# A change to a kernel

A Trainium2 kernel in raw Bass. Each change is traced through the code before it is run; then its result is given, and at the end why.

## The inputs

From the reference program:

~~~python
D_MODEL = 1024
BATCH = 1
SEQ = 1024
DEPTH = 1
N_HEADS = 8
HEAD_DIM = 64
N_KV_HEADS = 2
GROUP = N_HEADS // N_KV_HEADS
ATTN_WIDTH = N_HEADS * HEAD_DIM
KV_WIDTH = 2 * N_KV_HEADS * HEAD_DIM
N_NSA_BRANCHES = 3
CMP_BLOCK = 32
CMP_STRIDE = 16
CMP_HIDDEN = 64
SEL_BLOCK = 64
SEL_TOP_N = 16
WINDOW = 512
Q_BLOCK = 128
POOL_GROUPS = 4
POOL_GROUP_DIM = 128
POOL_WIDTH = POOL_GROUPS * POOL_GROUP_DIM
POOL_WINDOWS = (2, 4, 8, 16)
N_MIXERS = 2
D_FF = 4 * D_MODEL
IN_WIDTH = ATTN_WIDTH + N_NSA_BRANCHES * KV_WIDTH + N_NSA_BRANCHES * N_HEADS + POOL_WIDTH + N_MIXERS * D_MODEL
EPS = 1e-6
NEG = -1e30
FORCE = 1e6
kernel_name = "nsa_pool_gated_hybrid"
_drawn_inputs = setup_inputs
def setup_inputs(seed: int = 0) -> dict:
    key = jax.random.key(seed)
    ks = jax.random.split(key, 16)
    def nrm(k, shape, fan_in):
        return jax.random.normal(k, shape, jnp.float32) * (fan_in ** -0.5)
    def gain(k, shape):
        return 1.0 + 0.02 * jax.random.normal(k, shape, jnp.float32)
    return {
        "x": jax.random.normal(ks[0], (BATCH, SEQ, D_MODEL), jnp.float32),
        "norm1_g": gain(ks[1], (DEPTH, D_MODEL)),
        "w_in": nrm(ks[2], (DEPTH, D_MODEL, IN_WIDTH), D_MODEL),
        "cmp_pe": 0.02 * jax.random.normal(ks[3], (DEPTH, 2, CMP_BLOCK, HEAD_DIM), jnp.float32),
        "cmp_w1": nrm(ks[4], (DEPTH, 2, CMP_BLOCK, HEAD_DIM, CMP_HIDDEN), CMP_BLOCK * HEAD_DIM),
        "cmp_w2": nrm(ks[5], (DEPTH, 2, CMP_HIDDEN, HEAD_DIM), CMP_HIDDEN),
        "w_attn_proj": nrm(ks[6], (DEPTH, ATTN_WIDTH, D_MODEL), ATTN_WIDTH),
        "w_pool": nrm(ks[7], (DEPTH, POOL_GROUPS, POOL_GROUP_DIM, POOL_GROUP_DIM), POOL_GROUP_DIM),
        "pool_scale": gain(ks[8], (DEPTH, POOL_WIDTH)),
        "w_pool_proj": nrm(ks[9], (DEPTH, POOL_WIDTH, D_MODEL), POOL_WIDTH),
        "w_out": nrm(ks[10], (DEPTH, D_MODEL, D_MODEL), D_MODEL),
        "norm2_g": gain(ks[11], (DEPTH, D_MODEL)),
        "w_ff1": nrm(ks[12], (DEPTH, D_MODEL, D_FF), D_MODEL),
        "w_ff2": nrm(ks[13], (DEPTH, D_FF, D_MODEL), D_FF),
        "final_g": gain(ks[14], (D_MODEL,)),
    }
def setup_inputs(seed=0):
    import zlib
    import numpy as np
    out = dict(_drawn_inputs(seed))
    spreads = {}
    factors = {'norm1_g': 4.742,
     'cmp_pe': 200.0,
     'pool_scale': 18.338,
     'norm2_g': 13.312,
     'final_g': 23.653}
    for name, (base, spread) in spreads.items():
        noise = np.random.default_rng([zlib.crc32(name.encode()), seed]).standard_normal(out[name].shape)
        drawn = base * np.exp(spread * noise) if base else spread * noise
        out[name] = __import__('jax').numpy.asarray(drawn.astype(out[name].dtype))
    for name, factor in factors.items():
        out[name] = (out[name] * factor).astype(out[name].dtype)
    return out
~~~

## The kernel

This version passes the check below. Parts that the changes do not touch are left out, as marked.

~~~python
import concourse.bass as bass
from concourse import mybir
from contextlib import ExitStack
def hybrid_trunk(nc, x, norm1_g, w_in, cmp_pe, cmp_w1, cmp_w2, w_attn_proj, w_pool, pool_scale,
                 w_pool_proj, w_out, norm2_g, w_ff1, w_ff2, final_g, out):
    f32 = mybir.dt.float32
    f32r = mybir.dt.float32r
    ALU = mybir.AluOpType
    ACT = mybir.ActivationFunctionType
    P = 128
    S, D = x.shape[1], x.shape[2]
    KT = D // P
    TT = S // P
    HALF = 512
# ... lines 15 to 36 left out
    PAIRS = FF // (2 * P)
    RP = 2
    ROUNDS = PAIRS // RP
    I_B11, I_B21, I_T2, I_T1, I_T3, I_B22, I_T4, N_PROD = 0, 1, 2, 3, 4, 5, 6, 7
    QUADS = KT // 4
    SETS = RP + QUADS
    ITEMS = SETS * N_PROD
    DONE_ROUND = RP * N_PROD + QUADS * 2 * N_PROD
    COPIES = 3 * RP + 8 * QUADS
    SUMS = 3 * RP + 6 * QUADS
# ... lines 47 to 57 left out
    with ctx:
# ... lines 59 to 194 left out
        for part in range(2):
            for j in range(HK):
                for name in ("A11", "A12", "A22", "S1", "S2", "S3", "S4"):
                    if j < HK - 1 or name in ("A11", "S3"):
                        home = free_tiles.pop(0)
                    elif name in ("A12", "S1", "S2"):
# ... lines 201 to 204 left out
                    if part and name in ("S1", "S2", "S3", "S4"):
# ... lines 206 to 210 left out
        sums = [[at(f"csum{b}_{e}", [P, HALF], left[b] if e == 0 else spare[b]) for e in range(2)] for b in range(4)]
        t2 = at("t2", [P, HK, P], left[4])
        hid, hid_raw = {}, {}
        for q in range(RP):
            for c, name in enumerate(("A11", "A12", "A22", "S1", "S2", "S3", "S4")):
                for part in range(2):
                    hid[name, q, part] = at(f"h{name}_{q}_{part}", [P, HALF], hid_homes[q][2 * c + part], f32r)
                if name in ("S1", "S2", "S3", "S4"):
# ... lines 219 to 228 left out
        source = {I_B11: b11, I_B21: b21, I_T2: t2[:], I_T1: b11, I_T3: b12, I_B22: b22, I_T4: t2[:]}
# ... lines 230 to 250 left out
        u_done = sem("u_done")
# ... lines 252 to 283 left out
        t_ready, copied, summed = sem("t_ready"), sem("copied"), sem("summed")
# ... lines 285 to 288 left out
        added = [[sem(f"added{b}_{e}") for e in range(2)] for b in range(4)]
# ... lines 290 to 325 left out
        def up_done(p, i):
            return 2 * N5 + DONE_ROUND * (p // RP) + N_PROD * (p % RP) + i + 1
        def down_done(r, d, i, e):
            return 2 * N5 + DONE_ROUND * r + RP * N_PROD + 2 * N_PROD * d + 2 * i + e + 1
        def last_done(c):
            return 2 * N5 + DONE_ROUND * (ROUNDS - 1) + RP * N_PROD + c + 1
# ... lines 332 to 339 left out
        N_LAST = item(ROUNDS - 1, RP * N_PROD)
        def item_done(g):
            r, c = divmod(g, ITEMS)
            k, i = divmod(c, N_PROD)
            return up_done(RP * r + k, i) if k < RP else down_done(r, k - RP, i, 1)
# ... lines 345 to 352 left out
        HID_AT = {I_T2: 0, I_T3: 1, I_B22: 2, I_T4: 3}
        HID_NAME = ("A11", "A22", "A12", "S1")
        HID_LO = ("A11", "A22", "A12", "S2", "S1", "S3", "S4")
# ... lines 356 to 361 left out
        HI_ORDER = [(name, j) for j in range(HK) for name in ("A11", "S3")] + \
                   [(name, j) for j in range(HK) for name in ("A12", "A22", "S1", "S2", "S4")]
        LO_ORDER = [(name, j) for j in range(HK) for name in ("A11", "S3")] + \
                   [(name, j) for j in range(HK) for name in ("A12", "S2", "S1", "S4", "A22")]
        RAW_ORDER = [("S3", j) for j in range(HK)] + [(name, j) for j in range(HK) for name in ("S1", "S2", "S4")]
        PRODUCTS = (("A11", "X"), ("A12", "Z"), ("S2", "X"), ("S1", "Y"), ("S3", "X"), ("S4", "Y"), ("A22", "X"))
        def up_bank(p, which):
            q = p % RP
            return {"X": psU[:, 2 * (p // RP % 2) + q], "Y": psX[:, q], "Z": psX[:, 2 + q]}[which]
        def down_bank(r, d, which, e):
            return {"X": psU[:, 2 * ((r + 1 + d) % 2) + e], "Y": psX[:, e], "Z": psX[:, 2 + e]}[which]
# ... lines 373 to 381 left out
        def _(sp):
# ... lines 383 to 543 left out
            def load_set(n, c):
                r, k = divmod(n, SETS)
                p, d = RP * r + k, k - RP
                half, side = divmod(c, 2)
# ... lines 548 to 554 left out
            def load_down(m, split):
                sp.wait_ge(w_lo, split)
                sp.dma_start(raw_dn[m % 4][:], w_ff2_u[:, HK * (ROUNDS - 1):HK * ROUNDS, m * P:(m + 1) * P]).then_inc(dn_in[m % 4], 16)
            N_SETS = SETS * (ROUNDS - 1) + RP
# ... lines 559 to 563 left out
            for n in range(1, N_SETS):
                past = N5 + N_PROD * (n - 1)
                sp.wait_ge(w_lo, past + I_T1 + 1)
# ... lines 567 to 569 left out
                sp.wait_ge(w_lo, past + I_T3 + 1)
                load_set(n, 1)
                sp.wait_ge(w_lo, past + I_B22 + 1)
                load_set(n, 3)
            for m in range(KT):
                load_down(m, N5 + N_LAST - N_PROD + (I_T3, I_T3, I_T4, I_T4)[m] + 1 if m < 4 else N5 + N_LAST + m - 4 + 1)
# ... lines 576 to 578 left out
            sp.wait_ge(u_done, up_done(PAIRS - 1, N_PROD - 1))
            for b in range(4):
                for e in range(2):
                    sp.wait_ge(added[b][e], 16 * QUADS * (ROUNDS - 1))
# ... lines 583 to 596 left out
        def _(pool):
# ... lines 598 to 661 left out
            for r in range(ROUNDS - 1):
                for d in range(QUADS):
                    for c in range(4):
                        for e in range(2):
                            rows, cols = down_place(d, c, e)
                            if c == 3:
                                pool.wait_ge(copied, copied_down(r, d, 3, e))
# ... lines 669 to 671 left out
                            pool.dma_start(resid[rows, cols], sums[b][e][:], accum_op=ALU.add).then_inc(added[b][e], 16)
        @block.scalar
        def _(act):
            def split_hi(n, slot, raw_count, first=False, used=None):
                act.wait_ge(w_raw[slot], raw_count)
                if not first:
                    act.wait_ge(u_done, 2 * (n - 1) if used is None else used)
                nc.scalar.activation(whi[:, slot], wraw[:, slot], ACT.Copy).then_inc(w_hi, 1)
# ... lines 680 to 689 left out
            def h_high(t):
                act.wait_ge(xt_ready, t + 1)
                for q in range(2):
                    nc.scalar.activation(ahi[:, 4 * q:4 * q + 4, t * P:(t + 1) * P],
                                         turn_bank(t, q).rearrange("p (k t) -> p k t", k=4), ACT.Copy).then_inc(h_hi, 1)
# ... lines 695 to 718 left out
            def evac_proj(n, slot, col, reuse=None):
                act.wait_ge(u_done, 2 * n + 1)
                if reuse is not None:
                    act.wait_ge(st_proj[slot], reuse)
                nc.scalar.activation(stage[:, slot, 0:HALF], psU[:, proj_bank(n, 0)], ACT.Copy, scale=qscale[:, col]).then_inc(ev[0], 1)
            act.wait_ge(consts, 2)
            act.wait_ge(xs_ready, TT)
            def late_half_of_bias():
                act.wait_ge(misc, M_BIAS)
                nc.scalar.activation(cbh[:], psX[HD:P, (M_BIAS - 1) % 4, 0:4], ACT.Copy).then_inc(half_b, 1)
            def late_half_of(b):
                s = (M_KHID, M_VHID)[b]
                act.wait_ge(misc, s)
                nc.scalar.activation(cz[:], psX[HD:P, (s - 1) % 4, 0:P], ACT.Copy).then_inc(half_b, 1)
# ... lines 733 to 735 left out
            def value_hi(s, vt, q):
                act.wait_ge(misc, s)
                ps = psX[:, (s - 1) % 4].rearrange("p (t g d) -> p t g d", t=4, g=GROUPS)
                nc.scalar.activation(vt[:, 4 * q:4 * q + 4, :, 0:HD], ps, ACT.Copy).then_inc(v_hi, 1)
            def key_hi(dst, src, s):
                act.wait_ge(s, 32)
                nc.scalar.activation(dst[:], src[:], ACT.Copy).then_inc(k_hi, 1)
            def query_hi(it):
# ... lines 744 to 746 left out
                nc.scalar.activation(qh[:, it % 2], qraw[:, it % 2], ACT.Copy).then_inc(q_hi, 1)
# ... lines 748 to 781 left out
            def prob_hi(B, kind):
# ... lines 783 to 785 left out
                nc.scalar.activation(pth[:, B % 2], psX[:, B % 2], ACT.Copy).then_inc(pt_hi, 1)
            def out_half(it):
# ... lines 788 to 790 left out
                nc.scalar.activation(otmp[:], psX[HD:P, 2], ACT.Copy).then_inc(o_half, 1)
            def gate_hi(q, h):
                act.wait_ge(u_done, 2 * (NZ + q) + h + 1)
# ... lines 794 to 799 left out
                    exponentials(0, r, k)
                if r == 0:
                    gate_hi(0, 0)
            gate_hi(0, 1)
            for it in range(NIT):
                for r in range(GR):
                    if r == 0 and 1 <= it <= Z_STEPS:
                        gate_hi(it, 1)
                    if r == 0 and it == Z_STEPS + 1:
                        gate_hi(it, 0)
                    if r == 0 and it < Z_STEPS:
                        split_hi(NZ + it + 2, (NZ + it) % 2, raw_need(NZ + it + 2))
                    if r == 2 and it < Z_STEPS:
                        gate_hi(it + 1, 0)
                    if r == 1 and it + 2 < NIT:
                        query_hi(it + 2)
                    todo = chunk(it, r)
                    for k in range(max(len(todo), 3)):
                        if k < len(todo):
                            prob_hi(todo[k][0], todo[k][1])
                        if k < 3 and it + 1 < NIT:
                            exponentials(it + 1, r, k)
                out_half(it)
            def part_hi(dst, src):
                nc.scalar.activation(dst, src, ACT.Copy).then_inc(yo_hi, 1)
            split_hi(N3, N3 % 2, raw_need(N3))
            for h in range(2):
                part_hi(yhi[:, :, h * HALF:(h + 1) * HALF], yraw[:, :, h * HALF:(h + 1) * HALF])
            act.wait_ge(o_in[0], 16)
            part_hi(ohi[:, 0:2], oraw[0][:])
            act.wait_ge(o_in[1], 16)
            for h in range(2):
                part_hi(ohi[:, 2:4, h * HALF:(h + 1) * HALF], oraw[1][:, :, h * HALF:(h + 1) * HALF])
            gate_hi(2 * KT - 1, 1)
            act.wait_ge(yo_lo, 5)
            def mixed(m, u):
                act.wait_ge(xr_t, m + 1)
                nc.scalar.activation(xT[:, 0:4, bass.ds(P * m, P)],
                                     psX[:, 2 * u].rearrange("p (k t) -> p k t", k=4), ACT.Copy).then_inc(xT_a, 1)
                for h in range(2):
                    act.wait_ge(c_sum, 2 * m + h + 1)
                    nc.scalar.activation(ahi[:, bass.ds(m, 1), h * HALF:(h + 1) * HALF], ct[:, h:h + 1], ACT.Copy,
                                         scale=0.5).then_inc(c_hi, 1)
            with act.Fori(0, KT // 2) as j:
                for u in range(2):
                    n = N3 + u
                    split_hi(n + 1 + 2 * j, (n + 1) % 2, 32 * j + raw_need(n + 1))
                    mixed(2 * j + u, u)
            def item_hi(g):
                n, i = divmod(g, N_PROD)
                if g < N_LAST:
                    if i in (I_B11, I_B21):
                        act.wait_ge(up_in[2 * i], 16 * (n + 1))
                    if i == I_B22:
                        act.wait_ge(up_in[3], 16 * (n + 1))
                    if i in (I_T1, I_T2, I_T3, I_T4):
                        act.wait_ge(t_ready, 4 * n + {I_T1: 1, I_T2: 2, I_T3: 3, I_T4: 4}[i])
                else:
                    m = g - N_LAST
                    act.wait_ge(dn_in[m % 4], 16 * (m // 4 + 1))
                if g < 2:
                    act.wait_ge(u_done, 2 * (N5 - 1))
                elif g < RING:
                    act.wait_ge(u_done, 2 * N5)
                elif g < N_LAST + RING:
                    act.wait_ge(u_done, item_done(g - RING))
                else:
                    act.wait_ge(u_done, up_done(PAIRS - 1, N_PROD - 1))
                nc.scalar.activation(weights_of(g)[0], raw_of(g), ACT.Copy).then_inc(w_hi, 1)
            def op_high(name, j):
                dst = ops[name, j, 0][:]
                if name in ("S1", "S2", "S4"):
                    act.wait_ge(op_raw, RAW_ORDER.index((name, j)) + 1)
                    nc.scalar.activation(dst, raws[name, j][:], ACT.Copy).then_inc(op_hi, 1)
                elif name == "S3":
                    act.wait_ge(op_raw, RAW_ORDER.index((name, j)) + 1)
                    nc.scalar.activation(dst, raws[name, j][:], ACT.Copy, scale=g2[:, j:j + 1]).then_inc(op_hi, 1)
                else:
                    m, h = {"A11": (j, 0), "A12": (j + HK, 0), "A22": (j + HK, 1)}[name]
                    act.wait_ge(res[h], m + 1)
# ... lines 880 to 885 stand in the diff
            for m in range(KT):
                n = N4 + m
                if m < KT - 1:
                    split_hi(n + 1, (n + 1) % 2, raw_need(n + 1))
                else:
                    item_hi(0)
                    item_hi(1)
                j = m % HK
                if m < HK:
                    op_high("A11", j)
                    act.wait_ge(res[1], m + 1)
                    if j < HK - 1:
                        pre_product(j)
                    op_high("S3", j)
                else:
                    op_high("A12", j)
                    if j == HK - 1:
                        pre_product(j)
                    square_x(m, 0)
                    op_high("A22", j)
                    if j == HK - 1:
                        item_hi(2)
                    for name in ("S1", "S2"):
# ... lines 909 to 924 stand in the diff
                if d:
                    act.wait_ge(added[b][e], 16 * (QUADS * r + d))
                else:
                    act.wait_ge(hid_sum, 4 * (RP * r + e + 1))
                    act.wait_ge(hid_lo, hid_counts(RP * r + e)[0] + 3)
                nc.scalar.activation(sums[b][e][:], down_bank(r, d, which, e), ACT.Copy).then_inc(copied, 1)
            def hidden_hi(p, c):
                t = sums[SUM_TILE[c]][p % RP][:]
                act.wait_ge(relued, 4 * p + c + 1)
                nc.scalar.activation(t, t, ACT.Square).then_inc(squared, 1)
                if c < 3 or p >= PAIRS - RP:
                    if p == 1 and c == 0:
                        act.wait_ge(st_res, 16 * HALVES)
                    act.wait_ge(squared, 4 * p + c + 1)
                    nc.scalar.activation(hid[HID_NAME[c], p % RP, 0][:], t, ACT.Copy).then_inc(hid_hi, 1)
            def hidden_sums_hi(p, names):
                for name in names:
                    act.wait_ge(hid_sum, 4 * p + ("S1", "S2", "S4", "S3").index(name) + 1)
                    nc.scalar.activation(hid[name, p % RP, 0][:], hid_raw[name, p % RP][:], ACT.Copy).then_inc(hid_hi, 1)
            def root2_of():
                for h in range(2):
                    act.wait_ge(ms_done, 2)
                    nc.scalar.activation(inv2[:, h * HALF:(h + 1) * HALF], psU[:, 2 + h], ACT.Sqrt, scale=1.0 / D, bias=epsb[:]).then_inc(root2, 1)
            for r in range(ROUNDS):
                for k in range(SETS if r < ROUNDS - 1 else RP):
                    p, d = RP * r + k, k - RP
# ... lines 951 to 957 stand in the diff
                        if k >= RP and i in COPY_AT:
                            for e in range(2):
                                copy_down(r, d, i, e)
                        if tail:
                            hidden_sums_hi(p - 1, ("S3", "S4"))
# ... lines 963 to 974 stand in the diff
                if t:
                    act.wait_ge(fin_ss, t)
                nc.scalar.activation(sqo[:], fin_bank(t), ACT.Square, accum_out=ssum[:, t:t + 1]).then_inc(fin_ss, 1)
            def root_f(t):
                act.wait_ge(fin_ss, t + 1)
                nc.scalar.activation(msq[:, t:t + 1], ssum[:, t:t + 1], ACT.Sqrt, scale=1.0 / D, bias=epsb[:]).then_inc(fin_rms, 1)
            for m in range(RING, KT):
                item_hi(N_LAST + m)
            for i in range(HALVES):
                if FIN_STEP <= i < FIN_STEP + TT // 2:
                    square_f(i - FIN_STEP)
                    root_f(i - FIN_STEP)
            for t in range(TT // 2, TT):
                square_f(t)
                if t > TT // 2:
                    root_f(t - 1)
            root_f(TT - 1)
        @block.vector
        def _(dve):
            count = [0]
            def link(ins):
                count[0] += 1
                ins.then_inc(chain_v, 1)
                dve.wait_ge(chain_v, count[0])
            def split_lo(n, slot):
                dve.wait_ge(w_hi, n + 1)
                nc.vector.tensor_tensor(wlo[:, slot], wraw[:, slot], whi[:, slot].bitcast(f32), ALU.subtract).then_inc(w_lo, 1)
            def split_lo_gate(n, slot):
                dve.wait_ge(w_hi, n + 1)
                nc.vector.tensor_tensor(whi[:, slot, :, 32:32 + NG], wraw[:, slot, :, 0:NG], whi[:, slot, :, 0:NG].bitcast(f32),
                                        ALU.subtract).then_inc(w_lo, 1)
            def normalize(t):
                dve.wait_ge(rms_ready, t + 1)
                nc.vector.reciprocal(msq[:, t:t + 1], msq[:, t:t + 1]).then_inc(rstd_ready, 1)
                dve.wait_ge(rstd_ready, t + 1)
                xs = xt[:, t, :].rearrange("p (h n) -> p h n", h=2)
                nc.vector.scalar_tensor_tensor(out=xs, in0=xs, scalar=msq[:, t:t + 1], in1=g1b,
                                               op0=ALU.mult, op1=ALU.mult).then_inc(xs_ready, 1)
            def h_low(t):
                for q in range(2):
                    dve.wait_ge(h_hi, 2 * t + q + 1)
                    last = nc.vector.tensor_tensor(alo[:, 4 * q:4 * q + 4, t * P:(t + 1) * P],
                                                   turn_bank(t, q).rearrange("p (k t) -> p k t", k=4),
                                                   ahi[:, 4 * q:4 * q + 4, t * P:(t + 1) * P].bitcast(f32), ALU.subtract)
                last.then_inc(h_lo, 1)
            dve.wait_ge(consts, 2)
            dve.wait_ge(g1_ps, 1)
            for t in range(3):
                normalize(t)
            h_low(0)
            normalize(3)
            h_low(1)
            h_low(2)
            split_lo(0, 0)
            h_low(3)
            normalize(4)
            normalize(5)
            split_lo(1, 1)
            h_low(4)
            normalize(6)
            h_low(5)
            normalize(7)
            h_low(6)
            dve.wait_ge(gain_t, 1)
            nc.vector.tensor_copy(gcol[:], psU[:, 3, 0:KT + 4]).then_inc(gain_ready, 1)
            h_low(7)
            def evac_proj(n, slot, col, reuse=None):
                dve.wait_ge(u_done, 2 * n + 2 if n else 3)
                if reuse is not None:
                    dve.wait_ge(st_proj[slot], reuse)
                nc.vector.tensor_scalar(stage[:, slot, HALF:], psU[:, proj_bank(n, 1)], qscale[:, col], None, ALU.mult).then_inc(ev[1], 1)
            step = [0]
            def wait_misc():
                step[0] += 1
                dve.wait_ge(misc, step[0])
                return psX[:, (step[0] - 1) % 4]
            def pool_mix(k):
                cur, bufs = up[:, k], [tA, tB]
                for d in range(k + 1):
                    nxt = bufs[d % 2]
# ... lines 1055 to 1250 left out
            def mix(n, m, u):
# ... lines 1252 to 1254 left out
                for h in range(2):
                    dve.wait_ge(u_done, 2 * n + h + 1)
# ... lines 1257 to 1282 left out
            def combine(g):
                n, i = divmod(g, N_PROD)
                if g >= N_LAST or i > I_T1:
# ... lines 1286 to 1298 left out
            def op_rawly(name, j):
                m = j + HK
                dst = raws[name, j][:]
                if name == "S3":
                    nc.vector.tensor_tensor(dst, xT[:, j, 0:HALF], xT[:, j, HALF:], ALU.subtract).then_inc(op_raw, 1)
                    return
                if name == "S1":
                    dve.wait_ge(pre_ready, j + 1)
                    src, other, col, op1 = xT[:, m, HALF:], dst, m, ALU.add
                elif name == "S2":
                    dve.wait_ge(op_raw, RAW_ORDER.index(("S1", j)) + 1)
                    src, other, col, op1 = xT[:, j, 0:HALF], raws["S1", j][:], j, ALU.subtract
                else:
                    dve.wait_ge(op_raw, RAW_ORDER.index(("S2", j)) + 1)
                    src, other, col, op1 = xT[:, m, 0:HALF], raws["S2", j][:], m, ALU.add
                nc.vector.scalar_tensor_tensor(out=dst, in0=src, scalar=g2[:, col:col + 1], in1=other,
                                               op0=ALU.mult, op1=op1).then_inc(op_raw, 1)
            def op_low(name, j):
                dve.wait_ge(op_hi, HI_ORDER.index((name, j)) + 1)
                hi, lo = ops[name, j, 0][:].bitcast(f32), ops[name, j, 1][:]
                if name in ("S1", "S2", "S4"):
                    nc.vector.tensor_tensor(lo, raws[name, j][:], hi, ALU.subtract).then_inc(op_lo, 1)
                    return
                if name == "S3":
# ... lines 1323 to 1328 left out
            def residual(m, h):
                n, cols = N4 + m, slice(h * HALF, (h + 1) * HALF)
                dve.wait_ge(u_done, 2 * n + h + 1)
# ... lines 1332 to 1339 left out
            for m in range(KT):
# ... lines 1341 to 1352 left out
                if m < HK:
                    op_rawly("S3", j)
                    dve.wait_ge(op_raw, j + 1)
                    op_low("S3", j)
                    continue
                if j == HK - 1:
                    combine(1)
                op_rawly("S1", j)
                op_rawly("S2", j)
                if j == HK - 1:
                    item_lo(2)
                    combine(2)
                op_rawly("S4", j)
                op_low("S2", j)
                if j == HK - 1:
                    item_lo(3)
                    combine(3)
                op_low("S1", j)
                op_low("S4", j)
                op_low("A22", j)
                add_square(m, 1)
            def norm2_factor(h):
                cols = slice(h * HALF, (h + 1) * HALF)
                dve.wait_ge(root2, h + 1)
                nc.vector.reciprocal(inv2[:, cols], inv2[:, cols]).then_inc(inv_ready, 1)
            SUM_BANK = ("Z", "X", "Y", "X")
            def add_up(p, i):
                c = SUM_AT[i]
                t = sums[SUM_TILE[c]][p % RP][:]
                dve.wait_ge(copied, copied_up(p, (0, 2, 1)[c]))
                dve.wait_ge(u_done, up_done(p, i))
                nc.vector.tensor_tensor(t, up_bank(p, SUM_BANK[c]), t, ALU.add).then_inc(summed, 1)
            def relu(p, c):
                r, q = divmod(p, RP)
                t = sums[SUM_TILE[c]][q][:]
                if not p:
                    dve.wait_ge(inv_ready, 1 + c % 2)
                if c == 3:
                    dve.wait_ge(u_done, up_done(p, I_T4))
                    if r:
                        dve.wait_ge(added[3][q], 16 * QUADS * r)
                    src = up_bank(p, "X")
                else:
                    dve.wait_ge(summed, summed_up(p, c))
                    src = t
                nc.vector.scalar_tensor_tensor(out=t, in0=src, scalar=0.0, in1=inv2[:, tokens(c)], op0=ALU.max,
                                               op1=ALU.mult).then_inc(relued, 1)
            def hidden_lo(p, c):
                name = HID_NAME[c]
                done = hid_counts(p)[0] + c + 1
                dve.wait_ge(hid_hi, done)
                nc.vector.tensor_tensor(hid[name, p % RP, 1][:], sums[SUM_TILE[c]][p % RP][:],
                                        hid[name, p % RP, 0][:].bitcast(f32), ALU.subtract).then_inc(hid_lo, 1)
            def hidden_sums(p, names):
                q = p % RP
                a11, a12, a22, a21 = (sums[b][q][:] for b in range(4))
                s1, s2, s3, s4 = (hid_raw[name, q][:] for name in ("S1", "S2", "S3", "S4"))
                for name in names:
                    if name == "S1":
                        dve.wait_ge(squared, 4 * p + 4)
                        nc.vector.tensor_tensor(s1, a21, a22, ALU.add).then_inc(hid_sum, 1)
                    elif name == "S2":
                        dve.wait_ge(hid_sum, 4 * p + 1)
                        nc.vector.tensor_tensor(s2, a11, s1, ALU.subtract).then_inc(hid_sum, 1)
                    elif name == "S3":
                        nc.vector.tensor_tensor(s3, a11, a21, ALU.subtract).then_inc(hid_sum, 1)
                    else:
                        dve.wait_ge(hid_sum, 4 * p + 2)
                        nc.vector.tensor_tensor(s4, a12, s2, ALU.add).then_inc(hid_sum, 1)
            def hidden_sums_lo(p, names):
                q = p % RP
                for name in names:
                    dve.wait_ge(hid_hi, hid_count(p, name))
                    nc.vector.tensor_tensor(hid[name, q, 1][:], hid_raw[name, q][:], hid[name, q, 0][:].bitcast(f32),
                                            ALU.subtract).then_inc(hid_lo, 1)
            def add_down(r, d, i, e):
                c = SUM_AT[i]
                t = sums[SUM_TILE[c]][e][:]
                dve.wait_ge(copied, copied_down(r, d, (0, 2, 1)[c], e))
                dve.wait_ge(u_done, down_done(r, d, i, e))
                nc.vector.tensor_tensor(t, down_bank(r, d, SUM_BANK[c], e), t, ALU.add).then_inc(summed, 1)
            for r in range(ROUNDS):
                for k in range(SETS if r < ROUNDS - 1 else RP):
# ... lines 1436 to 1461 stand in the diff
                                add_down(r, d, i, e)
# ... lines 1463 to 1479 stand in the diff
            def result(t):
                dve.wait_ge(fin_rms, t + 1)
                nc.vector.reciprocal(msq[:, t:t + 1], msq[:, t:t + 1]).then_inc(fin_r, 1)
                dve.wait_ge(fin_r, t + 1)
                if t >= 2:
                    dve.wait_ge(st_out[t % 2], 16 * (t // 2))
                nc.vector.scalar_tensor_tensor(out=ost[:, t % 2], in0=fin_bank(t), scalar=msq[:, t:t + 1], in1=gfb[:],
                                               op0=ALU.mult, op1=ALU.mult).then_inc(fin_o, 1)
            for m in range(RING, KT):
                item_lo(N_LAST + m)
            for i in range(HALVES):
                m, h = i % KT, i // KT
                cols = slice(h * HALF, (h + 1) * HALF)
                dve.wait_ge(ld_res[i % 4], 16 * (i // 4 + 1))
                dve.wait_ge(u_done, last_done(i))
                nc.vector.tensor_tensor(xF[:, m, cols], psU[:, i % 4], xF[:, m, cols], ALU.add).then_inc(res[h], 1)
                if i == FIN_STEP:
                    dve.wait_ge(gf_in, 16)
                if FIN_STEP <= i < FIN_STEP + TT // 2:
                    result(i - FIN_STEP)
            for t in range(TT // 2, TT):
                if t > TT // 2:
                    result(t - 1)
            result(TT - 1)
        @block.tensor
        def _(pe):
            def three(ps, slot, k, w, hi, lo, cols, start, stop):
                nc.tensor.matmul(ps, whi[:, slot, w], hi[:, k, cols], start=start, stop=False)
                nc.tensor.matmul(ps, whi[:, slot, w], lo[:, k, cols], start=False, stop=False)
                return nc.tensor.matmul(ps, wlo[:, slot, w], hi[:, k, cols], start=False, stop=stop)
            def unit(n, slot, hi, lo, bank, before):
                pe.wait_ge(w_lo, n + 1)
                for h in range(2):
                    part(h, 0, KT, slot, hi, lo, bank, before)
            def part(h, k0, k1, slot, hi, lo, bank, before=None):
                for k in range(k0, k1):
                    if before:
                        before(h, k)
                    last = three(psU[:, bank + h], slot, k, k, hi, lo, slice(h * HALF, (h + 1) * HALF), k == 0, k == KT - 1)
                if k1 == KT:
                    last.then_inc(u_done, 1)
            pe.wait_ge(consts, 1)
            def keep_clock(n):
                for _ in range(n):
                    nc.tensor.matmul(psU[:, 0, 0:P], ident[:], ones[:], start=True, stop=True)
            keep_clock(1)
            pe.wait_ge(g1_in, 16)
            for h in range(2):
                last = nc.tensor.matmul(psU[:, 2 + h], ones[0:1, :], g1row[:, h * HALF:(h + 1) * HALF], start=True, stop=True)
            last.then_inc(g1_ps, 1)
            def turn_x(t):
                pe.wait_ge(xs_ready, t + 1)
                if t >= 2:
                    pe.wait_ge(h_lo, t - 1)
                for k in range(KT):
                    last = nc.tensor.transpose(turn_bank(t, k // 4)[:, (k % 4) * P:(k % 4 + 1) * P], xt[:, t, k * P:(k + 1) * P], ident[:])
                last.then_inc(xt_ready, 1)
            for t, spare in enumerate((5, 2, 6, 6)):
                keep_clock(spare)
                turn_x(t)
            keep_clock(10)
            pe.wait_ge(w_lo, 1)
            pe.wait_ge(h_lo, TT // 2)
            part(0, 0, 2, 0, ahi, alo, 0)
            turn_x(4)
            part(0, 2, 4, 0, ahi, alo, 0)
            turn_x(5)
            part(0, 4, KT, 0, ahi, alo, 0)
            turn_x(6)
            pe.wait_ge(w_lo, 2)
            part(0, 0, 2, 1, ahi, alo, proj_bank(1, 0))
            turn_x(7)
            pe.wait_ge(const_in, 32)
            nc.tensor.transpose(psU[:, 3, 0:KT + 4], grow[:], ident[0:KT + 4, 0:KT + 4]).then_inc(gain_t, 1)
            part(0, 2, KT, 1, ahi, alo, proj_bank(1, 0))
            def proj_before(n, peeled):
                def before(h, k):
                    if k == 0:
                        pe.wait_ge(h_lo, 4 * (h + 1))
                        if peeled >= 2:
# ... lines 1560 to 1563 left out
            def gate_unit(n, slot, before):
                pe.wait_ge(w_lo, n + 1)
                for h in range(2):
# ... lines 1567 to 1572 left out
                    last.then_inc(u_done, 1)
# ... lines 1574 to 1710 left out
            def gates(q, lo, hi):
                n, slot = NZ + q, (NZ + q) % 2
                for h, k in [divmod(c, KT) for c in range(lo, hi)]:
# ... lines 1714 to 1718 left out
                    if k == KT - 1:
                        last.then_inc(u_done, 1)
# ... lines 1721 to 1751 left out
            def mixers(n, slot, m, t_slot, peeled):
# ... lines 1753 to 1767 left out
                def attention_part(h):
# ... lines 1769 to 1772 left out
                    last.then_inc(u_done, 1)
# ... lines 1774 to 1800 left out
            def up_product(p, i):
                name, which = PRODUCTS[i]
                g = item(p // RP, N_PROD * (p % RP) + i)
                hi, lo = weights_of(g)
                ps = up_bank(p, which)
                pe.wait_ge(w_lo, N5 + g + 1)
                r, q = divmod(p, RP)
                if i == 0 and r == 0:
                    pe.wait_ge(res[q], KT - 1)
                elif i == 0:
                    pe.wait_ge(copied, copied_down(r - 1, 0, 3, q))
                elif i == I_B21 and r:
                    pe.wait_ge(summed, summed_down(r - 1, 1, 0, q))
                elif i == I_T2:
                    pe.wait_ge(copied, copied_up(p, 0))
                elif i == I_T1 and r:
                    pe.wait_ge(summed, summed_down(r - 1, 1, 2, q))
                elif i == I_T3:
                    pe.wait_ge(copied, copied_up(p, 1))
                elif i == I_B22:
                    pe.wait_ge(copied, copied_up(p, 2))
                elif i == I_T4:
                    pe.wait_ge(summed, summed_up(p, 1))
                first, more = i in (0, I_B21, I_T1), i in (I_T2, I_T3, I_B22, I_T4)
# ... lines 1825 to 1831 left out
                last.then_inc(u_done, 1)
            def down_product(r, d, i, e):
                name, which = PRODUCTS[i]
                g = item(r, N_PROD * (RP + d) + i)
                hi, lo = weights_of(g)
                ps = down_bank(r, d, which, e)
# ... lines 1838 to 1841 left out
                elif i == 0 and r:
                    pe.wait_ge(copied, copied_down(r - 1, 1, 3, e))
                elif i == 0:
                    pe.wait_ge(root2, 2)
                elif i == I_B21:
                    pe.wait_ge(summed, summed_down(r, 0, 0, e) if d else summed_up(RP * r + e, 0))
                elif i == I_T2:
                    pe.wait_ge(copied, copied_down(r, d, 0, e))
                elif i == I_T1:
                    pe.wait_ge(summed, summed_down(r, 0, 2, e) if d else summed_up(RP * r + e, 2))
                elif i == I_T3:
                    pe.wait_ge(copied, copied_down(r, d, 1, e))
                elif i == I_B22:
                    pe.wait_ge(copied, copied_down(r, d, 2, e))
                else:
                    pe.wait_ge(summed, summed_down(r, d, 1, e))
                first, more = i in (0, I_B21, I_T1), i in (I_T2, I_T3, I_B22, I_T4)
# ... lines 1859 to 1866 left out
                last.then_inc(u_done, 1)
            def down_part(g, h, ps, first):
                hi, lo = weights_of(g)
                for k in range(HK):
                    q, t = divmod(k, 2)
                    name = (("A11", "A12"), ("S1", "A22"))[h][t]
                    if first:
                        pe.wait_ge(hid_lo, hid_count(RP * (ROUNDS - 1) + q, name))
# ... lines 1875 to 1878 left out
                last.then_inc(u_done, 1)
# ... lines 1880 to 1883 left out
            for r in range(ROUNDS):
                for p in range(RP * r, RP * (r + 1)):
                    for i in range(N_PROD):
                        up_product(p, i)
                        if p == 0 and i == I_T2:
                            norm2_sums()
                if r == ROUNDS - 1:
                    break
                for d in range(QUADS):
# ... lines 1893 to 1902 left out
            for i in range(HALVES):
# ... lines 1904 to 1906 left out
                if i < 2:
                    pe.wait_ge(copied, copied_down(ROUNDS - 2, 1, 3, i))
# ... lines 1909 to 1938 left out
~~~

## The check

Each version is built for the chip and then run in the instruction-level simulator with its race detector on. The run must end, and the outputs must be finite and agree with the reference within bounds. A version can fail by a data race, a semaphore race, a deadlock, NaN or inf, wrong values, a read of memory that it has not written, or a refusal by the build. The simulator fills memory that was never written with NaN and refuses most reads of bytes that still belong to an earlier tile.

## Change 1, to the kernel above

~~~diff
--- before.py
+++ after.py
@@ -880,6 +880,14 @@
                     nc.scalar.activation(dst, xT[:, m, h * HALF:(h + 1) * HALF], ACT.Copy, scale=g2[:, m:m + 1]).then_inc(op_hi, 1)
             def pre_product(j):
                 nc.scalar.activation(raws["S1", j][:], xT[:, j, HALF:], ACT.Copy, scale=g2[:, j:j + 1]).then_inc(pre_ready, 1)
+            COPY_AT = {0: (0, "X"), I_T2: (1, "X"), I_T1: (2, "Y"), I_T4: (3, "X")}
+            def copy_up(p, i):
+                r, q = divmod(p, RP)
+                b, which = COPY_AT[i]
+                act.wait_ge(u_done, up_done(p, i))
+                if r:
+                    act.wait_ge(added[b][q], 16 * QUADS * r)
+                nc.scalar.activation(sums[b][q][:], up_bank(p, which), ACT.Copy).then_inc(copied, 1)
             def square_x(m, h):
                 act.wait_ge(sq_sum, 2 * m + h)
                 nc.scalar.activation(sqt[:], xT[:, m, h * HALF:(h + 1) * HALF], ACT.Square).then_inc(sq_ready, 1)
@@ -909,16 +917,9 @@
                         op_high(name, j)
                     if j == HK - 1:
                         item_hi(3)
+                        copy_up(0, 0)
                     op_high("S4", j)
                     square_x(m, 1)
-            COPY_AT = {0: (0, "X"), I_T2: (1, "X"), I_T1: (2, "Y"), I_T4: (3, "X")}
-            def copy_up(p, i):
-                r, q = divmod(p, RP)
-                b, which = COPY_AT[i]
-                act.wait_ge(u_done, up_done(p, i))
-                if r:
-                    act.wait_ge(added[b][q], 16 * QUADS * r)
-                nc.scalar.activation(sums[b][q][:], up_bank(p, which), ACT.Copy).then_inc(copied, 1)
             def copy_down(r, d, i, e):
                 b, which = COPY_AT[i]
                 act.wait_ge(u_done, down_done(r, d, i, e))
@@ -951,7 +952,7 @@
                     for i in range(N_PROD):
                         g = item(r, N_PROD * k + i)
                         tail = i == 0 and 1 <= k <= RP and r < ROUNDS - 1
-                        if k < RP and i in (0, I_T2, I_T1):
+                        if k < RP and i in (0, I_T2, I_T1) and p + i:
                             copy_up(p, i)
                         if tail:
                             hidden_sums_hi(p - 1, ("S2", "S1"))
@@ -963,12 +964,9 @@
                         item_hi(g + RING)
                         if p == 0 and i == I_T2:
                             root2_of()
-                        if p == 0 and i == I_B22:
+                        if p == 0 and i == I_T3:
                             hidden_hi(p, 0)
-                        if p == 0 and i == I_T4:
-                            for c in (1, 2, 3):
-                                hidden_hi(p, c)
-                        if k < RP and p and i in HID_AT:
+                        if k < RP and i in HID_AT and p + HID_AT[i]:
                             hidden_hi(p, HID_AT[i])
             def square_f(t):
                 act.wait_ge(fin_t, t + 1)
@@ -1436,26 +1434,22 @@
                     p, d = RP * r + k, k - RP
                     for i in range(N_PROD):
                         g = item(r, N_PROD * k + i)
-                        if i == 0 and 1 <= k <= RP and r < ROUNDS - 1:
+                        tail = i == 0 and 1 <= k <= RP and r < ROUNDS - 1
+                        if tail and k == RP:
                             hidden_sums(p - 1, ("S1", "S2", "S4"))
-                            if k == RP:
-                                hidden_sums_lo(p - 1, ("S2", "S1"))
+                            hidden_sums_lo(p - 1, ("S2", "S1"))
                             hidden_sums(p - 1, ("S3",))
+                        if tail:
                             item_lo(g - 1 + RING)
                             combine(g - 1 + RING)
                         if k < RP and i in SUM_AT:
                             if i != I_T4:
                                 add_up(p, i)
-                            if p:
+                            if p == 0 and i == I_T3:
+                                relu(p, 0)
+                            if p or i != I_B21:
                                 relu(p, SUM_AT[i])
-                        if p == 0 and i == I_B22:
-                            relu(p, 0)
-                        if p == 0 and i == I_T4:
-                            for c in (1, 2, 3):
-                                relu(p, c)
                         if k < RP and i == I_T4:
-                            if not p:
-                                hidden_lo(p, 1)
                             hidden_lo(p, 2)
                         if k >= RP and i in SUM_AT and i != I_T4:
                             for e in range(2):
@@ -1463,17 +1457,16 @@
                         if k >= RP or i != I_T4 or r == ROUNDS - 1:
                             item_lo(g + RING)
                             combine(g + RING)
-                        if i == 0 and 1 <= k <= RP and r < ROUNDS - 1:
-                            if k < RP:
-                                hidden_sums_lo(p - 1, ("S2", "S1"))
+                        if tail and k < RP:
+                            hidden_sums(p - 1, ("S1", "S2", "S4", "S3"))
+                            hidden_sums_lo(p - 1, ("S2", "S1"))
+                        if tail:
                             hidden_sums_lo(p - 1, ("S3", "S4"))
-                        if p == 0 and i in (I_T1, I_T3):
-                            norm2_factor(i == I_T3)
-                        if p == 0 and i == I_B22:
+                        if p == 0 and i in (I_T2, I_T1):
+                            norm2_factor(i == I_T1)
+                        if k < RP and i == (I_T2 if p else I_T3):
                             hidden_lo(p, 0)
-                        if k < RP and p and i == I_T2:
-                            hidden_lo(p, 0)
-                        if k < RP and p and i == I_T3:
+                        if k < RP and i == I_T3:
                             hidden_lo(p, 1)
                         if k < RP and i == I_T4 and r == ROUNDS - 1:
                             hidden_lo(p, 3)
~~~

### Trace

1. Hunks in order.
 - ACT, first hunk: `COPY_AT` and `copy_up` are defined earlier, unchanged in body (`sums[b][q]`, `up_bank`, `u_done`, `added`, `copied`).
 - ACT, tail of the `m` loop: `copy_up(0, 0)` is added at m = KT-1 after `item_hi(3)`; the old definitions are removed.
 - ACT, round loop head: the `copy_up` condition gains `and p + i`.
 - ACT, round loop end: for p = 0, `hidden_hi` c = 0 and 1 move to I_T3, c = 2 to I_B22, c = 3 to I_T4 (`relued`, `squared`, `hid_hi`).
 - DVE, first part: `hidden_sums(p - 1, ...)` before `item_lo` is kept only for k == RP; `relu` for p = 0 moves up (c = 0, 1 at I_T3, 2 at I_B22, 3 at I_T4).
 - DVE, second part: for k < RP, `hidden_sums` and its low halves move after `item_lo(g + RING)`; `norm2_factor` moves to I_T2 and I_T1; the p = 0 `hidden_lo` calls move to I_T3.

2. Names and sizes. D_FF = 4096, so PAIRS = 16, RP = 2, ROUNDS = 8, QUADS = 2, SETS = 4, N_PROD = 7, ITEMS = 28. RING itself is in left-out lines. ACT calls `item_hi(0)` to `item_hi(3)` before the rounds and then `item_hi(g + RING)` from g = 0, so a gapless sequence gives RING = 4. `copy_up` uses `up_bank`, `sums` and `up_done`, all bound before the ACT body, and `COPY_AT` stands before its call.

3. `copy_up(0, 0)` moved forward. Question: can ACT stall here on a product that needs later ACT work?
 It waits `u_done` at 2*N5 + 1. `up_product(0, 0)` uses A11 and item 0, with `pe.wait_ge(w_lo, N5 + g + 1)` and `pe.wait_ge(res[q], KT - 1)`. The A11 high halves are issued for m < HK and `item_hi(0)` earlier in the same trip. The DVE's `item_lo(0)` is in left-out lines, but it must precede `item_lo(2)` to keep the `w_lo` order, and `item_lo(2)` stands in the m = KT-1 trip before `op_low("S2", j)`. Nothing printed before it needs the S4 high half or `square_x(7, 1)`, the two ACT calls behind the copy. No cycle appears.
 Question: does the earlier write to `sums[0][0]` hit live bytes? Its home is `left[0]`, whose aliases are in left-out lines. Only two ACT calls changed sides. `op_high("S4", j)` reads `raws["S4", j]` and writes the S4 operand, which PE still reads for later pairs; `square_x` reads xT and writes `sqt`. No printed line shows an overlap.
 Count: the copy remains the first `copied` increment, and `p + i` is 0 only for p = 0, i = 0, so it is issued once.

4. ACT for p = 0, with HID_AT = {T2: 0, T3: 1, B22: 2, T4: 3}.
 - i = 0, 1: `item_hi(4)`, `item_hi(5)`.
 - i = 2: copy, `item_hi(6)`, `root2_of`; p + HID_AT = 0, so no `hidden_hi`.
 - i = 3: copy, `item_hi(7)`.
 - i = 4: `item_hi(8)`, `hidden_hi(0, 0)`, `hidden_hi(0, 1)`.
 - i = 5: `item_hi(9)`, `hidden_hi(0, 2)`.
 - i = 6: `item_hi(10)`, `hidden_hi(0, 3)`.
 Each c occurs once and in order, so `relued` 1 to 4 and `squared` 1 to 4 keep their meanings.

5. DVE for p = 0. The literal table SUM_AT is left out, but banks and tiles imply B21: 0, T3: 1, B22: 2, T4: 3.
 - i = 1: `add_up` gives `summed` 1; no relu.
 - i = 2: `item_lo(6)`, then `norm2_factor(0)` on `root2` >= 1; ACT issues `root2_of` just after `item_hi(6)`, and `ms_done` follows PE's `norm2_sums()` after T2.
 - i = 3: `item_lo(7)`, `norm2_factor(1)`.
 - i = 4: `add_up`, `relu(0, 0)` on `inv_ready` 1, `relu(0, 1)` on `inv_ready` 2, both already supplied; `item_lo(8)`; `hidden_lo(0, 0)` and `hidden_lo(0, 1)` on `hid_hi` 1 and 2, supplied by ACT's i = 4 trip.
 - i = 5: `add_up`, `relu(0, 2)`, `item_lo(9)`.
 - i = 6: `relu(0, 3)`, `hidden_lo(0, 2)` on `hid_hi` 3.
 The p = 0 handshake closes: each ACT `hidden_hi` needs a relu that DVE issues before the low half that waits for it. `item_lo(10)` is postponed by `i != I_T4`.

6. The next trip, r = 0, k = 1, i = 0: p = 1, g = 7, and `tail` is true since 1 <= k <= RP and r < 7. DVE order in the new version:
 - `if tail and k == RP` is false (k = 1, RP = 2), so no `hidden_sums` here.
 - `if tail`: `item_lo(g - 1 + RING)` = `item_lo(10)`, `combine(10)`. `item_hi(10)` was issued at ACT's previous trip, so this passes.
 - `if k >= RP or i != I_T4 ...` holds with i = 0: `item_lo(11)`, `combine(11)`.
 - Only then `hidden_sums(p - 1, ("S1", "S2", "S4", "S3"))` for pair 0.

7. ACT order in the same trip, left in place by the diff:
 - `copy_up(1, 0)`, waiting on PE's first product of pair 1.
 - `if tail: hidden_sums_hi(p - 1, ("S2", "S1"))`, that is, `act.wait_ge(hid_sum, 4 * p + ... + 1)` with pair 0: `hid_sum` >= 2 for S2.
 - `if tail: hidden_sums_hi(p - 1, ("S3", "S4"))`, needing `hid_sum` 4 and 3.
 - `item_hi(g + RING)` = `item_hi(11)`, the only producer of item 11's high half.

8. Question: does `item_lo(11)` really need `item_hi(11)`? Its body is left out. The printed siblings `split_lo` and `split_lo_gate` take `dve.wait_ge(w_hi, n + 1)` and subtract the high half from the raw one. PE takes `weights_of(g)` as a hi and lo pair behind `w_lo` alone, and ACT writes `weights_of(g)[0]`, so the low half of item 11 can only be formed after `item_hi(11)`, with `w_hi` ordering it.

9. The waits joined: DVE stands at `item_lo(11)` until ACT issues `item_hi(11)`. ACT stands at `hidden_sums_hi(0, ("S2", "S1"))` until `hid_sum` reaches 2. The only increments of `hid_sum` are in DVE's `hidden_sums`, now behind `item_lo(11)`; the value is still 0, since pair 0 is the first. The Trainium skill's architecture page gives each engine its own instruction stream, joined only by semaphores, and its PSUM page calls the ScalarE and VectorE queues strict FIFO, so neither can step past its wait. PE cannot help, since it increments neither semaphore. Before the change, DVE ran `hidden_sums(p - 1, ...)` ahead of both `item_lo` calls, which broke this cycle.

10. Remaining places. At k = 2, `tail and k == RP` still places `hidden_sums` ahead of `item_lo`, the order ACT expects. Without tail (the last round), `hidden_sums` is not called from this block. These places add no second fault.

11. Weighing: the early `copy_up` and p = 0 reshuffle close on their semaphores, apart from unseen tile aliases. The cycle at pair 1's first product occurs on every schedule, since it depends only on program order in two queues. The forecast is a deadlock there between ACT on `hid_sum` and DVE on `w_hi`.

Verdict before the run: it deadlocks (chance of passing: 4 in 100).

### Result

The version deadlocked.

~~~text
DeadlockException: Deadlock detected!
simulate(): machine quiescent with 18 timeline(s) still parked — deadlock:
  core 0 I-1247: parked on SemWait { wait: SyncWait { sync_type: semaphore, id: 210, ant_name: Some("summed"), wait_mode: sem_ge_imm, wait_value: Some(7), wait_reg: None }, receive_overhead_ns: 8 }
  core 0 I-12751: parked on SemWait { wait: SyncWait { sync_type: semaphore, id: 114, ant_name: Some("w_lo"), wait_mode: sem_ge_imm, wait_value: Some(59), wait_reg: None }, receive_overhead_ns: 12 }
  core 0 I-2848: parked on SemWait { wait: SyncWait { sync_type: semaphore, id: 220, ant_name: Some("hid_sum"), wait_mode: sem_ge_imm, wait_value: Some(2), wait_reg: None }, receive_overhead_ns: 8 }
  core 0 I-6502: parked on SemWait { wait: SyncWait { sync_type: semaphore, id: 113, ant_name: Some("w_hi"), wait_mode: sem_ge_imm, wait_value: Some(59), wait_reg: None }, receive_overhead_ns: 7 }
[cut]
~~~

## Trying a fix

Step 9 found it: `w_hi` 59 is DVE at item 11 and `hid_sum` 2 is ACT at S2; the message is cut there. For `tail and k < RP`, `item_hi(g + RING)` must precede both `hidden_sums_hi` calls, preserving the new DVE order; `k == RP` already matches.

~~~diff
--- before.py
+++ after.py
@@ -955,4 +955,6 @@
                         if k < RP and i in (0, I_T2, I_T1) and p + i:
                             copy_up(p, i)
+                        if tail and k < RP:
+                            item_hi(g + RING)
                         if tail:
                             hidden_sums_hi(p - 1, ("S2", "S1"))
@@ -962,5 +964,6 @@
                         if tail:
                             hidden_sums_hi(p - 1, ("S3", "S4"))
-                        item_hi(g + RING)
+                        if not (tail and k < RP):
+                            item_hi(g + RING)
                         if p == 0 and i == I_T2:
                             root2_of()
~~~

`item_hi(11)` needs `t_ready` 7, likely supplied by `combine(10)` or earlier, and the end of item 7, which `copy_up(1, 0)` already awaited. DVE can then pass item 11 and form the sums ACT awaits next. Each item is still issued once, in order, so the `w_hi` and `hid_hi` counts stand. The main risk is a race hidden so far, from the earlier `copy_up(0, 0)` or pair 0 writes over aliased tiles. A pass is likelier. Chance of passing: 82 in 100.

The patched version passed the check.

The run confirms that this order gets past the cycle, and no race hidden before appears, though the version was not run on a chip. The patch cures the fault with no added wait. It keeps the DVE order of the change and gives up only the ACT order in which the sums' high halves preceded that item. Moving DVE's `hidden_sums` ahead of `item_lo(g + RING)` is the other place. The `w_hi` reading and the `t_ready` supply rest on left-out lines.

## Why change 1 failed

The rule comes from the code and the skill pages named in step 9: two in-order streams deadlock when each engine's wait needs an increment that lies behind the other's wait. The original kernel was protected because DVE ran `hidden_sums` ahead of both `item_lo` calls. A chip would hang too, because these are real semaphore waits that nothing can meet (not run).

The trace in hindsight. The forecast was right, and steps 6 to 9 decided it.

Step 1 is false in small places. "c = 3 to I_T4" is listed as a move of `hidden_hi`, but c = 3 was already issued at I_T4. The same holds for `relu` with c = 3. "the p = 0 `hidden_lo` calls move to I_T3" fails for `hidden_lo(0, 2)`, which stays at I_T4. Lastly, "`hidden_sums` and its low halves move after `item_lo(g + RING)`" is false for the low halves: for k < RP the old DVE code already ran both `hidden_sums_lo` calls after it, and only `hidden_sums` moved. None of these affects the finding.

The result supports step 8, which inferred the `w_hi` wait from siblings because the body of `item_lo` is left out. RING = 4 and the SUM_AT order were also inferred. The tile aliases of step 3 rested on left-out lines, though the patched version passes with the early copy kept.

To carry over. When a change moves a producing block past another call on one engine, read the partner engine's order at that same trip: check that whatever the call now in front waits for is issued ahead of the partner's wait on the moved block.
